# A change to a kernel

A Trainium2 kernel in raw Bass. Each change is traced through the code before it is run; then its result is given, and at the end why.

## The inputs

From the reference program:

~~~python
D_MODEL = 1024
BATCH = 1
SEQ = 128
DEPTH = 4
DEC_BATCH = 1
DEC_SEQ = 128
PAST_LEN = 128
GRID_W = 64
N_MIXERS = 3
N_POOL_LAYERS = (DEPTH + 2) // 3
N_ATTN_LAYERS = (DEPTH + 1) // 3
N_FOURIER_LAYERS = DEPTH // 3
POOL_WINDOWS = (2, 4, 8, 16)
POOL_GROUPS = 4
POOL_CH = D_MODEL // POOL_GROUPS
HEAD_DIM = 64
N_HEADS = D_MODEL // HEAD_DIM
WIN_ROWS = 8
WIN_COLS = 16
FOURIER_GROUPS = 4
N_EXPERTS = 16
N_EXPERT_GROUPS = 4
EXPERTS_PER_GROUP = N_EXPERTS // N_EXPERT_GROUPS
TOP_K = 2
D_EXPERT = 512
EPS = 1e-6
ATTN_SCALE = HEAD_DIM ** -0.5
kernel_name = 'hybrid_pool_natten_fourier_moe_dit_step'
_drawn_inputs = setup_inputs
def setup_inputs(seed: int = 0) -> dict:
    key = jax.random.key(seed)
    kk = jax.random.split(key, 24)
    D = D_MODEL
    def nrm(k, shape, s):
        return jax.random.normal(k, shape, jnp.float32) * s
    return {
        'x_prompt': nrm(kk[0], (BATCH, SEQ, D), 1.0),
        'x_sample': nrm(kk[1], (DEC_BATCH, DEC_SEQ, D), 1.0),
        'cache_k': nrm(kk[2], (DEC_BATCH, N_ATTN_LAYERS, PAST_LEN, N_HEADS, HEAD_DIM), 1.0),
        'cache_v': nrm(kk[3], (DEC_BATCH, N_ATTN_LAYERS, PAST_LEN, N_HEADS, HEAD_DIM), 1.0),
        'c': nrm(kk[4], (DEC_BATCH, D), 1.0),
        'c_ctx': nrm(kk[5], (D,), 1.0),
        'ada_w': nrm(kk[6], (DEPTH, D, 6 * D), 0.5 * D ** -0.5),
        'ada_b': nrm(kk[7], (DEPTH, 6 * D), 0.01),
        'norm1_g': 1.0 + nrm(kk[8], (DEPTH, D), 0.1),
        'norm2_g': 1.0 + nrm(kk[9], (DEPTH, D), 0.1),
        'pool_w': nrm(kk[10], (N_POOL_LAYERS, POOL_GROUPS, POOL_CH, POOL_CH), POOL_CH ** -0.5),
        'pool_scale': 1.0 + nrm(kk[11], (N_POOL_LAYERS, D), 0.1),
        'attn_wqkv': nrm(kk[12], (N_ATTN_LAYERS, D, 3 * D), D ** -0.5),
        'attn_wo': nrm(kk[13], (N_ATTN_LAYERS, D, D), D ** -0.5),
        'attn_rpb': nrm(kk[14], (N_ATTN_LAYERS, N_HEADS, 2 * WIN_ROWS - 1, 2 * WIN_COLS - 1), 0.1),
        'fourier_w': nrm(kk[15], (N_FOURIER_LAYERS, D, D), D ** -0.5),
        'router_w': nrm(kk[16], (D, N_EXPERTS), D ** -0.5),
        'router_b': nrm(kk[17], (N_EXPERTS,), 0.01),
        'moe_w_gate': nrm(kk[18], (DEPTH, N_EXPERTS, D, D_EXPERT), D ** -0.5),
        'moe_w_up': nrm(kk[19], (DEPTH, N_EXPERTS, D, D_EXPERT), D ** -0.5),
        'moe_w_down': nrm(kk[20], (DEPTH, N_EXPERTS, D_EXPERT, D), D_EXPERT ** -0.5),
        'final_norm_g': 1.0 + nrm(kk[21], (D,), 0.1),
    }
def setup_inputs(seed=0):
    import zlib
    import numpy as np
    out = dict(_drawn_inputs(seed))
    spreads = {}
    factors = {}
    for name, (base, spread) in spreads.items():
        noise = np.random.default_rng([zlib.crc32(name.encode()), seed]).standard_normal(out[name].shape)
        drawn = base * np.exp(spread * noise) if base else spread * noise
        out[name] = __import__('jax').numpy.asarray(drawn.astype(out[name].dtype))
    for name, factor in factors.items():
        out[name] = (out[name] * factor).astype(out[name].dtype)
    return out
~~~

## The kernel

This version passes the check below. Parts that the changes do not touch are left out, as marked.

~~~python
from contextlib import ExitStack
import numpy as np
import concourse.bass as bass
from concourse import mybir
F32 = mybir.dt.float32
F32R = mybir.dt.float32r
I32 = mybir.dt.int32
ALU = mybir.AluOpType
ACT = mybir.ActivationFunctionType
AX_X = mybir.AxisListType.X
P = 128
D = 1024
DB = D // P
SEQ = 128
NSEQ = 2
T = NSEQ * SEQ
DEPTH = 4
HEADS = 16
HD = 64
PAIRS = HEADS // 2
E = 16
GROUP = 4
NG = E // GROUP
F = 512
FB = F // P
SLOTS = 64
MAX_ROUNDS = T // SLOTS
EPS = 1e-6
SCALE = HD ** -0.5
GRID_W = 64
WIN_ROWS, WIN_COLS = 8, 16
MASKED = -8e30
KINDS = [l % 3 for l in range(DEPTH)]
HALF = D // 2
RING = 12
UNIT = 2048
THIRDS = 3
ADA_UNITS = DB
def ada_units(t):
    return [("ada", t, b) for b in range(ADA_UNITS)]
def matrix_units(name, c):
    return [(name, c, h) for h in range(2)]
BEFORE_EXPERTS = [
    ada_units(0) + [("pool", 0, 0)] + ada_units(1) + ada_units(2) + ada_units(3)[:4],
    ada_units(3)[4:] + matrix_units("qkv", 0) + matrix_units("qkv", 2) + ada_units(4)
    + matrix_units("qkv", 4) + ada_units(5) + matrix_units("qkv", 1) + ada_units(6)[:4] + matrix_units("qkv", 3) + ada_units(6)[4:]
    + matrix_units("qkv", 5) + ada_units(7) + matrix_units("wo", 0) + ada_units(8)[:4] + matrix_units("wo", 1) + ada_units(8)[4:],
    ada_units(9) + matrix_units("four", 0) + ada_units(10)[:4] + matrix_units("four", 1) + ada_units(10)[4:],
    ada_units(11)[:4] + [("pool", 1, 0)] + ada_units(11)[4:],
]
FILLS = {1: (3, [4, 5, 8, 8]), 2: (9, [0, 1, 5, 5]), 3: (11, [0, 1, 3, 4])}
GROUP_UNITS = [
    (kind, e, h)
    for block, e in (("gu", 0), ("gu", 1), ("dn", 0), ("gu", 2), ("gu", 3), ("dn", 1), ("dn", 2), ("dn", 3))
    for kind, h in ([("gate", 0), ("up", 0), ("gate", 1), ("up", 1)] if block == "gu" else [("dn", 0), ("dn", 1)])
]
NU = len(GROUP_UNITS)
AT_IN_GROUP = {u: i for i, u in enumerate(GROUP_UNITS)}
LAYER_UNITS = NG * NU
SIDES = [{0: "spare", 7: "rows", 9: "channels"}] + [
    {0: "spare", 1: "gates", 2: "turned", 3: "behind", 7: "rows", 9: "channels"}] * (DEPTH - 1)
SIDE_UNITS = [{GROUP_UNITS[i]: side for i, side in of.items()} for of in SIDES]
RING_UNITS = [[i for i in range(NU) if i not in of] for of in SIDES]
SIDES_BEFORE = [sum(len(of) for of in SIDES[:l]) for l in range(DEPTH + 1)]
AHEAD_OF_SIDES = 8
def side_landed(side, l):
    return 16 * sum(1 for of in SIDES[:l + 1] if side in of.values())
UNIT_AT, EXPERTS_AT, FIRST_OF_LAYER = {}, [], []
_n = 0
for _l in range(DEPTH):
    FIRST_OF_LAYER.append(_n)
    for _u in BEFORE_EXPERTS[_l]:
        UNIT_AT[_u] = _n
        _n += 1
    EXPERTS_AT.append(_n)
    _n += LAYER_UNITS
def place(u, l):
    v = u - EXPERTS_AT[l]
    return u - SIDES_BEFORE[l] - sum(1 for i in SIDES[l] if i < v)
def place_later(u, l):
    return u - SIDES_BEFORE[l + 1]
USE_OF = {}
for _l in range(DEPTH):
    for _u in range(FIRST_OF_LAYER[_l], EXPERTS_AT[_l] + NU):
        if _u - EXPERTS_AT[_l] not in SIDES[_l]:
            USE_OF[place(_u, _l)] = _u
    for _u in range(EXPERTS_AT[_l] + NU, EXPERTS_AT[_l] + LAYER_UNITS):
        USE_OF[place_later(_u, _l)] = _u
B_GU, B_T, B_Y, B_G, B_ACC = 0, 1, 2, 3, 4
B_ADA = B_G
TURNED_BANKS = [B_T, B_Y, B_G]
DOWN_BANKS = [B_G, B_Y]
ACTS = 3
GATES_W = 2 * GROUP
# ... lines 95 to 101 stand in the diff
TURNED_BEFORE = [n - (n > 4) for n in range(2 * DEPTH)]
GROWN_BY = {3 * l + c: 2 * l + c for l in range(DEPTH) for c in (1, 2)}
C_IDENT, C_TRI, C_ONES, C_IOTA, C_SEL = 0, 128, 256, 384, 512
C_LIMITS, C_BEFORE, C_THRESH, C_PARTS, C_END = 1024, 1027, 1043, 1083, 1099
VALS = NSEQ * NG + NSEQ
def host_constants():
    i = np.arange(P)
    base = np.zeros((P, C_END), np.float32)
    base[:, C_IDENT:C_IDENT + P] = np.eye(P)
    base[:, C_TRI:C_TRI + P] = i[:, None] < i[None, :]
    base[:, C_ONES:C_ONES + P] = 1.0
    base[:, C_IOTA:C_IOTA + P] = (i % SLOTS)[None, :]
    sel = np.zeros((P, 4, P), np.float32)
    for s in range(NSEQ):
        for j in range(2):
            sel[32 * j + s, 2 * s + j, :] = 1.0
            sel[64 + 32 * j + s, s, 64 * j:64 * (j + 1)] = 1.0
    base[:, C_SEL:C_SEL + 4 * P] = sel.reshape(P, 4 * P)
    base[:, C_LIMITS:C_LIMITS + 3] = SLOTS * np.arange(1, 4)[None, :]
    j = np.arange(GROUP)
    base[:, C_BEFORE:C_BEFORE + 16] = (j[None, :] < j[:, None]).reshape(1, 16)
    base[:, C_THRESH:C_THRESH + 4 * VALS] = np.concatenate([np.tile(j - 1, NSEQ * NG), np.tile(j - 2, NSEQ)])[None, :]
    base[:, C_PARTS:C_PARTS + E] = i[:, None] % 32 == np.arange(E)[None, :]
    pool = np.zeros((P, 4, P), np.float32)
    for g, win in enumerate((2, 4, 8, 16)):
        lo = np.clip(i - win // 2, 0, SEQ)
        hi = np.clip(i - win // 2 + win, 0, SEQ)
        inside = (i[:, None] >= lo[None, :]) & (i[:, None] < hi[None, :])
        pool[:, g, :] = inside / (hi - lo)[None, :] - np.eye(P)
    attn = np.zeros((P, 2, P), np.float32)
    cq = i % GRID_W
    start = np.clip(cq - WIN_COLS // 2, 0, GRID_W - WIN_COLS)
    ok = (cq[None, :] >= start[:, None]) & (cq[None, :] < start[:, None] + WIN_COLS)
    attn[:, 0, :] = np.where(ok, 0.0, MASKED)
    attn[i, 1, (i // GRID_W) * GRID_W + GRID_W - 1 - cq] = 1.0
    four = np.zeros((P, P + 2 * 512), np.float32)
    half = SEQ // 2
    wn = 2 * np.pi * np.outer(i, i) / SEQ
    four[:, 0:half + 1] = np.cos(wn[:, 0:half + 1]) / np.sqrt(SEQ)
    four[:, half + 1:SEQ] = -np.sin(wn[:, 1:half]) / np.sqrt(SEQ)
    c = np.arange(256)
    wc = 2 * np.pi * np.outer(c, c) / 256
    both = np.concatenate([np.cos(wc), np.sin(wc)], axis=1) / 16.0
    four[:, P:P + 1024] = both.reshape(2, P, 512).transpose(1, 0, 2).reshape(P, 1024)
    return {"k_base": base, "k_pool": pool.reshape(P, 512), "k_attn": attn.reshape(P, 256), "k_four": four}
def landed(at, l, base):
    return base * 32 + (16 * (at // RING + 1) - 128 * l)
def used(u, l, base):
    return base * NU + (u + 1 - LAYER_UNITS * l)
def build(nc, x_prompt, x_sample, cache_k, cache_v, c, c_ctx, ada_w, ada_b, norm1_g, norm2_g, pool_w,
          pool_scale, attn_wqkv, attn_wo, attn_rpb, fourier_w, router_w, router_b, moe_w_gate, moe_w_up,
          moe_w_down, final_norm_g, k_base, k_pool, k_attn, k_four,
          y_prompt, y_sample, new_cache_k, new_cache_v):
    ctx = ExitStack()
    with ctx:
        def sb(name, shape, dt=F32, stack=ctx):
            return stack.enter_context(nc.sbuf_tensor(name, shape, dt))
        def sem(name):
            return ctx.enter_context(nc.semaphore(name))
        x = sb("x", [P, NSEQ, D])
        ring = sb("ring", [P, RING, UNIT])
        const = sb("const", [P, C_END])
        mods = sb("mods", [P, DEPTH, 6 * DB, NSEQ])
        amul = sb("amul", [P, DEPTH, 2, DB, NSEQ])
        vecs = sb("vecs", [P, 80])
        cact = sb("cact", [P, DB, 32])
        rw = sb("rw", [P, DB, 32])
        rb = sb("rb", [P, E])
        gb = sb("gb", [P, NSEQ, D])
        bias = gb.rearrange("p s (h k) -> p (s h) k", k=P)
        y = gb[:, 0, :].rearrange("p (s d) -> p s d", s=NSEQ)
        acts = gb[:, 1, 0:ACTS * FB * SLOTS].rearrange("p (a j c) -> p a j c", a=ACTS, j=FB)
        g2x = sb("g2x", [P, NSEQ, HALF])
        grow = sb("grow", [P, 2, 512])
        rows = sb("rows", [P, 512])
        adabr = sb("adabr", [P, 2, 512])
        ssq = sb("ssq", [P, NSEQ, 4])
        ss = sb("ss", [P, NSEQ])
# ... lines 180 to 202 left out
        ident = const[:, C_IDENT:C_IDENT + P]
        tri = const[:, C_TRI:C_TRI + P]
        ones = const[:, C_ONES:C_ONES + P]
        iota = const[:, C_IOTA:C_IOTA + SLOTS]
        limits = const[:, C_LIMITS:C_LIMITS + 3]
        before = const[:, C_BEFORE:C_BEFORE + 16]
        thresh = const[:, C_THRESH:C_THRESH + 4 * VALS].rearrange("p (n e) -> p n e", e=GROUP)
        parts = const[:, C_PARTS:C_PARTS + E]
# ... lines 211 to 272 left out
        psr = {0: psr_first, DEPTH - 1: grow[:, (DEPTH - 1) % 2, :]}
# ... lines 274 to 276 left out
        ps = ctx.enter_context(nc.psum_tensor("ps", [P, 8, 512], F32))
# ... lines 278 to 295 left out
        s_mod = sem("s_mod")
# ... lines 297 to 299 left out
        s_bc2 = sem("s_bc2")
        s_g2x = sem("s_g2x")
# ... lines 302 to 337 left out
        s_f2 = sem("s_f2")
        s_f2a = sem("s_f2a")
# ... lines 340 to 379 left out
        SUM_BANKS = [0, 1, 2, B_ACC + 2]
        SPECTRUM_BANKS = [4, 5, 7, 6]
        COS, SIN = SEQ // 2 + 1, SEQ // 2 - 1
# ... lines 383 to 387 left out
        def _(sp):
# ... lines 389 to 453 left out
            for s in range(NSEQ):
                for r in range(2):
                    sp.wait_ge(s_yo, 2 * s + r + 1)
                    cols = slice(r * HALF, (r + 1) * HALF)
                    sp.dma_start((y_prompt, y_sample)[s][0][:, cols], x[:, s, cols]).then_inc(s_out, 16)
            sp.wait_ge(s_out, 64)
        @block.gpsimd
        def _(pool):
            def ada_bias(t):
                if t >= 2:
                    pool.wait_ge(s_rows, t - 1)
                l, cc = t // THIRDS, t % THIRDS
                for j in range(4):
                    at = cc * UNIT + j * 512
# ... lines 468 to 490 left out
            pool.wait_ge(s_bias, 32)
            pool.dma_start(ck[:, :], cache_k[0, 0].rearrange("m h d -> m (h d)")).then_inc(s_ck, 16)
            pool.dma_start(cv[:, :], cache_v[0, 0].rearrange("m h d -> m (h d)")).then_inc(s_ck, 16)
            pool.dma_start(kattn[:, :, :].rearrange("p a t -> p (a t)"), k_attn).then_inc(s_ck, 16)
            for t in range(4, 6):
                ada_bias(t)
            pool.wait_ge(s_hp, 12)
            for r in range(2):
                for kr in range(2):
                    src = bass.AP(tensor=bias_dram.tensor, offset=(kr - r + 1) * P,
                                  ap=[[1, GRID_W], [3 * P, HEADS], [1, GRID_W]])
                    pool.dma_start(braw[r * GRID_W:(r + 1) * GRID_W, :, kr * GRID_W:(kr + 1) * GRID_W], src).then_inc(s_bias, 16)
            ada_bias(6)
            ada_bias(7)
            pool.wait_ge(s_ja, EMPTIED_BY[K_TURN1][0])
            pool.dma_start(new_cache_k[0, 0].rearrange("m h d -> m (h d)"), knew[:, :]).then_inc(s_kv, 16)
            pool.dma_start(new_cache_v[0, 0].rearrange("m h d -> m (h d)"), vtok[:, 0, :]).then_inc(s_kv, 16)
            for t in range(8, 10):
                ada_bias(t)
            pool.wait_ge(s_kv, 32)
            pool.wait_ge(s_behind, 1)
            pool.dma_start(kfour[:, :], k_four).then_inc(s_kc, 16)
            pool_scale_rows(1)
            ada_bias(10)
            ada_bias(11)
            pool.wait_ge(s_behind, 2)
            pool.dma_start(kpool[:, :, :].rearrange("p g t -> p (g t)"), k_pool).then_inc(s_kc, 16)
            pool.wait_ge(s_behind, DEPTH - 1)
            pool.dma_start(gain[:, :], final_norm_g.partition_broadcast(P)).then_inc(s_kc, 16)
        @block.scalar
        def _(ac):
            ac.dma_start(vrow[0:8, :], c_ctx.rearrange("(b p) -> b p", p=P)).then_inc(s_vec_in, 16)
            ac.dma_start(vrow[8:16, :], c.rearrange("a (b p) -> (a b) p", p=P)).then_inc(s_vec_in, 16)
            ac.dma_start(const[:, :], k_base).then_inc(s_vec_in, 16)
            ac.dma_start(vrow[16:48, :], norm1_g.rearrange("l (b p) -> (l b) p", p=P)).then_inc(s_vec_in, 16)
            ac.dma_start(vrow[48:80, :], norm2_g.rearrange("l (b p) -> (l b) p", p=P)).then_inc(s_vec_in, 16)
            ac.dma_start(x[:, 0, :], x_prompt[0]).then_inc(s_x_in, 16)
            ac.dma_start(x[:, 1, :], x_sample[0]).then_inc(s_x_in, 16)
            ac.wait_ge(s_zero, 4)
            ac.dma_start(rw[:, :, 0:E], router_w.rearrange("(b p) e -> p b e", p=P)).then_inc(s_rw_in, 16)
            ac.dma_start(rb[:, :], router_b.partition_broadcast(P)).then_inc(s_rw_in, 16)
            ac.wait_ge(s_vecs, 1)
            nc.scalar.activation(cact[:, :, 0:NSEQ], cond.rearrange("p (s b) -> p b s", s=NSEQ), ACT.Silu).then_inc(s_cact, 1)
            def square(src, s, i, at, wide):
                nc.scalar.activation(xh[:, s, at:at + wide], src, ACT.Square, accum_out=ssq[:, s, i:i + 1]).then_inc(s_sq, 1)
            def normed_rows(n, src):
                ac.wait_ge(s_ms, n + 1)
                nc.scalar.activation(rt[:, :], ms[:, :], ACT.Sqrt).then_inc(s_rt, 1)
                if n == 2 * DEPTH:
                    return
                ac.wait_ge(s_rs, n + 1)
                for r in range(2):
                    nc.scalar.activation(xh[:, 0, r * HALF:(r + 1) * HALF], src[r], ACT.Copy, scale=rs[:, 0:1]).then_inc(s_xha, 1)
            X_ROWS = [x[:, 0, r * HALF:(r + 1) * HALF] for r in range(2)]
            SUMS = [ps[:, B_ACC + r, :] for r in range(2)]
            def squares_of_sums(l, base):
                ac.wait_ge(s_cmb, base * 4)
                for r in range(2):
                    square(SUMS[r], 0, r, r * HALF, HALF)
                ac.wait_ge(s_xd, 2 * l - 1)
                square(x[:, 1, 0:HALF], 1, 0, 0, HALF)
            def new_rows():
                for r in range(2):
                    nc.scalar.activation(X_ROWS[r], SUMS[r], ACT.Copy).then_inc(s_xa, 1)
            def modulated(l, which, n):
                ac.wait_ge(s_mod, 3 * l + (1 if which == 0 else 3))
                for j in (0, 2):
                    ac.wait_ge(s_hp, 4 * TURNED_BEFORE[n] + j + 1)
                    for b in (2 * j, 2 * j + 1):
                        for s in range(NSEQ):
                            at = (b % 2) * T + s * SEQ
                            ins = nc.scalar.activation(hT[:, b, s * SEQ:(s + 1) * SEQ], ps[:, HT_BANKS[n % 2][j], at:at + SEQ],
                                                       ACT.Identity, scale=amul[:, l, which, b, s:s + 1],
                                                       bias=mods[:, l, 3 * which * DB + b, s:s + 1])
                    ins.then_inc(s_ha, 1)
            def first_gate_rows(l, s):
                for j in range(2):
                    ac.wait_ge(s_bc1, 4 * l + 2 * s + j + 1)
                    nc.scalar.activation(gb[:, s, j * HALF:(j + 1) * HALF], ps[:, GATE_BANKS[l][s][j], :],
# ... lines 570 to 576 stand in the diff
                    if KINDS[l] != 0:
                        second_gate_row(l, s)
            def mixer_pool(l):
                j = l // 3
                for g in (0, 2):
                    ac.wait_ge(s_z, 3 * j + g + 1)
                    nc.scalar.activation(ztok[:, g, :, :].rearrange("p s n -> p (s n)"), ps[:, B_ACC + g, :],
                                         ACT.Copy).then_inc(s_za, 1)
                gate_rows(l)
                for g in range(4):
                    ac.wait_ge(s_xr, XR_BEFORE[l] + g + 1)
                    for s in range(NSEQ):
                        square(x[:, s, g * 256:(g + 1) * 256], s, g, g * 256, 256)
            def projected(l):
                for i in range(4):
                    ac.wait_ge(s_xr, XR_BEFORE[l] + i + 1)
                    cc, s = i // 2, i % 2
                    square(x[:, s, cc * HALF:(cc + 1) * HALF], s, cc, cc * HALF, HALF)
            def attention(l, base):
                def empty(i, dst):
                    if i in CLOSES:
                        ac.wait_ge(s_used, used(UNIT_AT[("qkv", CLOSES[i], 1)], l, base))
                    else:
                        ac.wait_ge(s_job, JOB_DONE[i])
                    nc.scalar.activation(dst, ps[:, JOB_BANK[i], :], ACT.Copy).then_inc(s_ja, 1)
                def blocks(of, b, n):
                    return of[:, b:b + n, :].rearrange("p d t -> p (d t)")
                def exps(hp):
                    ac.wait_ge(s_max, hp + 1)
                    if hp >= 2:
                        ac.wait_ge(s_pt2, hp - 1)
                    for e in range(2):
                        for half, (a, b) in enumerate(((0, P), (P, 3 * P))):
                            nc.scalar.activation(soft[:, hp % 2, e, a:b], ps[:, 6 + e, a:b], ACT.Exp, scale=SCALE,
                                                 bias=mstat[:, hp % 2, 1, 2 * e + half:2 * e + half + 1],
                                                 accum_out=mstat[:, hp % 2, 2, 2 * e + half:2 * e + half + 1]
                                                 ).then_inc(s_exp, 1)
                def copy_turned(hp):
                    ac.wait_ge(s_pt2, hp + 1)
                    if hp >= 2:
                        ac.wait_ge(s_o, hp - 1)
                    nc.scalar.activation(pT[:, hp % 2, :, :], ps[:, 0:2, 0:3 * P], ACT.Copy).then_inc(s_pts, 1)
                empty(Q0, blocks(qT, 0, 2))
                empty(K0, blocks(kT, 0, 2))
                for n in range(2):
                    empty(CK_TURNS + n, blocks(ckT, 4 * n, 4))
                empty(K_TURN0, knew[:, 0:512])
                exps(0)
                empty(V0, vtok[:, 0, 0:512])
                copy_turned(0)
                exps(1)
                copy_turned(1)
                exps(2)
                empty(Q1A, blocks(qT, 4, 2))
                copy_turned(2)
                exps(3)
                copy_turned(3)
                empty(K1A, blocks(kT, 4, 2))
                exps(4)
                copy_turned(4)
                exps(5)
                empty(V1A, vtok[:, 0, 512:1024])
                copy_turned(5)
                empty(K_TURN1, knew[:, 512:1024])
                exps(6)
                copy_turned(6)
                exps(7)
                copy_turned(7)
                gate_rows(l)
                nc.scalar.preload_act_table(ACT.Sqrt)
                projected(l)
            def token_sums(l):
                ac.wait_ge(s_mod, 3 * l + 1)
                for j in range(0, 4, 2):
                    ac.wait_ge(s_f1, j + 1)
                    for b in (2 * j, 2 * j + 1):
                        for s in range(NSEQ):
                            at = (b % 2) * T + s * SEQ
                            ins = nc.scalar.activation(fsum[:, b, s * SEQ:(s + 1) * SEQ], ps[:, SUM_BANKS[j], at:at + SEQ],
                                                       ACT.Copy, scale=amul[:, l, 0, b, s:s + 1])
                    ins.then_inc(s_f1a, 1)
            def fourier(l):
                for i in range(4):
                    ac.wait_ge(s_f2, i + 1)
                    bank = ps[:, SPECTRUM_BANKS[i], :]
                    nc.scalar.activation(fsine[:, i, :, 0:SIN], bank[:, SINES_AT:512].rearrange("p (c n) -> p c n", n=SIN),
                                         ACT.Copy).then_inc(s_f2a, 1)
                    first = bank[:, 0:SINES_AT].rearrange("p (c n) -> p c n", n=COS)
                    for c in range(2 * NSEQ):
                        g, s = 2 * (i // 2) + c // NSEQ, c % NSEQ
                        ends = fT[:, 2 * g + i % 2, s * SEQ:(s + 1) * SEQ].rearrange("p (e n) -> p e n", e=2)[:, :, 0]
                        ins = nc.scalar.activation(ends, first[:, c, 0:COS:COS - 1], ACT.Copy)
                    ins.then_inc(s_f2a, 1)
                gate_rows(l)
                projected(l)
            def router(l):
# ... lines 673 to 675 left out
                def high(i):
                    ac.wait_ge(s_tok, 4 * l + i + 1)
                    m = (i % 2) * 64
                    nc.scalar.activation(h_hi[:, i // 2, :].rearrange("p (b m) -> p b m", b=DB)[:, :, m:m + 64],
                                         ps[:, TOKEN_BANKS[i], :].rearrange("p (m b) -> p b m", b=DB), ACT.Copy).then_inc(s_thi, 1)
# ... lines 681 to 687 left out
            def group(l, it, first):
# ... lines 689 to 691 left out
                for j in range(4):
                    ac.wait_ge(s_ga, it4 + (j + 1))
                    nc.scalar.activation(xg[:, 2 * j:2 * j + 2, :, :].rearrange("p b e s -> p (b e s)"),
                                         ps[:, (B_G, B_T)[j % 2], :], ACT.Copy).then_inc(s_xg, 1)
                def copy_gate_up(e):
                    ac.wait_ge(s_used, used(EXPERTS_AT[l] + AT_IN_GROUP[("up", e, 1)], l, it))
                    nc.scalar.activation(gu[:, :, :], ps[:, B_GU, :].rearrange("p (m j) -> p j m", j=FB),
                                         ACT.Copy).then_inc(s_guc, 1)
# ... lines 700 to 703 left out
                def high_y(e):
                    if e > 0 or not first:
                        ac.wait_ge(s_cmb, it4 + e)
                    for s in range(NSEQ):
                        ac.wait_ge(s_yf, it8 + (2 * e + s + 1))
                        nc.scalar.activation(y_hi[:, s, :], y[:, s, :], ACT.Copy).then_inc(s_yh, 1)
                copy_gate_up(0)
                for i in range(3):
                    n = min(3, GROUP * NSEQ - 3 * i)
                    ac.wait_ge(s_oht, it3 + (i + 1))
                    nc.scalar.activation(onehotT[:, 3 * i:3 * i + n, :].rearrange("p e t -> p (e t)"),
                                         ps[:, TURNED_BANKS[i], 0:n * TURNED_W], ACT.Copy).then_inc(s_ohs, 1)
# ... lines 716 to 763 left out
        def _(v):
            links = [0]
            def link(ins):
                links[0] += 1
                ins.then_inc(s_link, 1)
# ... lines 769 to 774 left out
            v.memset(grow[:, :, :], 0.0).then_inc(s_y, 2 * GROUP)
# ... lines 776 to 801 left out
            def modulated(l, which, n):
                v.wait_ge(s_mod, 3 * l + (1 if which == 0 else 3))
                for j in (1, 3):
                    v.wait_ge(s_hp, 4 * TURNED_BEFORE[n] + j + 1)
                    for b in (2 * j, 2 * j + 1):
                        for s in range(NSEQ):
                            at = (b % 2) * T + s * SEQ
                            ins = v.tensor_scalar(hT[:, b, s * SEQ:(s + 1) * SEQ], ps[:, HT_BANKS[n % 2][j], at:at + SEQ],
                                                  amul[:, l, which, b, s:s + 1], mods[:, l, 3 * which * DB + b, s:s + 1],
                                                  ALU.mult, ALU.add)
                    ins.then_inc(s_hd, 1)
            def ada_rows(t, l, base):
                v.wait_ge(s_used, used(UNIT_AT[("ada", t, ADA_UNITS - 1)], l, base))
                v.wait_ge(s_adab[t % 2], 64 * (t // 2 + 1))
                v.tensor_tensor(rows[:, :], ps[:, B_ADA, :], adabr[:, t % 2, :], ALU.add).then_inc(s_rows, 1)
                of, cc = t // THIRDS, t % THIRDS
                if cc > 0:
                    v.wait_ge(s_rows, t + 1)
                half = slice(0, 64) if cc == 1 else slice(64, 128)
                if cc == 1 and KINDS[of] == 0:
                    v.wait_ge(s_psr, 32 * (of // 3 + 1))
                    v.tensor_tensor(grow[half, of % 2, :], rows[half, :], psr[of][half, :], ALU.mult).then_inc(s_grow, 1)
                elif cc > 0:
                    v.tensor_copy(grow[half, of % 2, :], rows[half, :]).then_inc(s_grow, 1)
            def ada_begun(t, l, base):
                v.wait_ge(s_used, used(UNIT_AT[("ada", t, 3)], l, base))
                v.wait_ge(s_adab[t % 2], 64 * (t // 2 + 1))
                v.tensor_tensor(adabr[:, t % 2, :], ps[:, B_ADA, :], adabr[:, t % 2, :], ALU.add).then_inc(s_begun, 1)
                v.wait_ge(s_begun, 1)
            def ada_mods(t):
                of, cc = t // THIRDS, t % THIRDS
                v.wait_ge(s_adat, t + 1)
                ins = v.tensor_copy(mods[:, of, cc * 16:(cc + 1) * 16, :].rearrange("p (j m) s -> p j m s", j=4),
                                    ps[:, B_ADA, :].rearrange("p (m j r) -> p j m r", m=4, j=4)[:, :, :, 0:NSEQ])
                if cc == 1:
                    ins.then_inc(s_mod, 1)
                else:
                    link(ins)
                    which = cc // 2
                    gain = vecs[:, 16 + which * 32 + of * DB:16 + which * 32 + (of + 1) * DB]
                    v.scalar_tensor_tensor(amul[:, of, which, :, :], mods[:, of, (1 + 3 * which) * DB:(2 + 3 * which) * DB, :], 1.0,
                                           gain.unsqueeze(2).to_broadcast([P, DB, NSEQ]), ALU.add, ALU.mult).then_inc(s_mod, 1)
# ... lines 844 to 852 left out
            def pool_added(l):
                j = l // 3
                v.wait_ge(s_gb, 4 * (l + 1))
                for g in range(4):
                    v.wait_ge(s_pm, 4 * j + g + 1)
                    cols = slice(g * 256, (g + 1) * 256)
                    add_piece(ps[:, B_ACC + g, :].rearrange("p (s n) -> p s n", s=NSEQ), gb[:, :, cols],
                              x[:, :, cols])
            def projected(l, name, done_before, banks):
                for cc in range(2):
                    cols = slice(cc * HALF, (cc + 1) * HALF)
                    v.wait_ge(s_gb, 4 * l + 2)
                    v.wait_ge(s_out0, done_before + cc + 1)
                    add_piece(ps[:, banks[2 * cc], :], gb[:, 0, cols], x[:, 0, cols])
                    v.wait_ge(s_gb, 4 * l + 4)
                    v.wait_ge(s_used, used(UNIT_AT[(name, cc, 1)], l, bases[l]))
                    add_piece(ps[:, banks[2 * cc + 1], :], gb[:, 1, cols], x[:, 1, cols])
            def attention(l):
# ... lines 871 to 879 left out
                def bias_max(hp):
                    par = hp % 2
                    v.wait_ge(s_sc, hp + 1)
                    banks = ps[:, 6:8, 0:3 * P]
                    v.tensor_reduce(mstat[:, par, 0, 0:4:2], banks[:, :, 0:P], AX_X, ALU.max)
                    link(v.tensor_tensor(banks[:, :, P:2 * P], banks[:, :, P:2 * P], bias[:, 2 * hp:2 * hp + 2, :], ALU.add))
                    link(v.tensor_reduce(mstat[:, par, 0, 1:4:2], banks[:, :, P:3 * P], AX_X, ALU.max))
                    v.tensor_scalar(mstat[:, par, 1, :], mstat[:, par, 0, :], -SCALE, None, ALU.mult).then_inc(s_max, 1)
                def normalise(hp):
# ... lines 889 to 891 left out
                    for half, (a, b) in enumerate(((0, P), (P, 3 * P))):
                        r = mstat[:, par, 0, half:4:2].unsqueeze(2).to_broadcast([P, 2, b - a])
                        ins = v.tensor_tensor(soft[:, par, :, a:b], soft[:, par, :, a:b], r, ALU.mult)
                    ins.then_inc(s_prob, 1)
# ... lines 896 to 943 left out
            def token_sums(l):
                v.wait_ge(s_mod, 3 * l + 1)
                for j in range(1, 4, 2):
                    v.wait_ge(s_f1, j + 1)
                    for b in (2 * j, 2 * j + 1):
                        for s in range(NSEQ):
                            at = (b % 2) * T + s * SEQ
                            ins = v.tensor_scalar(fsum[:, b, s * SEQ:(s + 1) * SEQ], ps[:, SUM_BANKS[j], at:at + SEQ],
                                                  amul[:, l, 0, b, s:s + 1], None, ALU.mult)
                    ins.then_inc(s_f1d, 1)
# ... lines 954 to 957 left out
            def fourier(l):
                def spectrum(i):
# ... lines 960 to 962 left out
                    for c in range(2):
# ... lines 964 to 967 left out
                        ins = v.tensor_tensor(down, cosine, sine, ALU.subtract)
                    ins.then_inc(s_f2d, 1)
# ... lines 970 to 983 left out
            def router(l):
# ... lines 985 to 993 left out
                for i in range(3):
                    m = 3 - i
                    ins = v.tensor_tensor(r_pair[:, :, at:at + m], sel[:, :, i:i + 1].to_broadcast([P, NSEQ * NG, m]),
                                          sel[:, :, i + 1:4], ALU.add)
                    at += m
                link(ins)
# ... lines 1000 to 1025 left out
            def after_first_places(l):
# ... lines 1027 to 1030 left out
                for s in range(NSEQ):
                    ins = v.tensor_scalar(gx[:, :, s, :], r_w[:, s, :].rearrange("p (g e) -> p g e", g=NG),
                                          r_den[:, s:s + 1], None, ALU.mult)
                link(ins)
# ... lines 1035 to 1045 left out
            for l in range(DEPTH):
# ... lines 1047 to 1103 left out
                def gate_columns(group, count):
                    gate = gx[:, :, :, :].rearrange("p g s e -> p (g s e)")[:, bass.ds(group * 8, 8)].rearrange("p (s e) -> p s e", s=NSEQ)
                    cols = idg[:, :, SEQ:TURNED_W].rearrange("p s (e i) -> p s e i", i=2)
                    v.tensor_copy(cols[:, :, :, 0], gate).then_inc(s_idg, 1)
                    v.wait_ge(s_idg, count * 2 + (NSEQ - 1))
                    v.tensor_tensor(cols[:, :, :, 1], gate, cols[:, :, :, 0].bitcast(F32), ALU.subtract).then_inc(s_idg, 1)
                def group(it, k_next, first):
# ... lines 1111 to 1118 left out
                    def output(e):
                        v.wait_ge(s_used, used(EXPERTS_AT[l] + AT_IN_GROUP[("dn", e, 1)], l, it))
                        v.wait_ge(s_y, it8 + (2 * GROUP + 2 * e))
                        for s in range(NSEQ):
                            v.scalar_tensor_tensor(y[:, s, :], ps[:, DOWN_BANKS[e % 2], :], gslot[:, e:e + 1], g2x[:, s, :],
# ... lines 1124 to 1156 left out
                after_first_places(l)
                gate_columns(0, base + (l + 1))
                rounds_of(l)
                if l == 0:
                    ada_begun(3, 0, 0)
                v.wait_ge(s_g2x, 2 * (l + 1))
                group(v.snap(base + 0), 1, True)
                n = v.value_load(rounds[0:1, l:l + 1], min_val=1, max_val=MAX_ROUNDS)
                with v.Fori(1, n * NG) as k:
                    group(v.snap(base + k), v.snap(k + 1), False)
                bases.append(v.snap(base + n * NG))
            new_rows(DEPTH, bases[DEPTH])
            norm_chain(2 * DEPTH)
            v.wait_ge(s_kc, 64)
            for s in range(NSEQ):
                for r in range(2):
                    cols = slice(r * HALF, (r + 1) * HALF)
                    src = ps[:, B_ACC + r, :] if s == 0 else x[:, s, cols]
                    v.scalar_tensor_tensor(x[:, s, cols], src, rs[:, s:s + 1], gain[:, cols],
                                           ALU.mult, ALU.mult).then_inc(s_yo, 1)
        @block.tensor
        def _(pe):
            def unit(u, l, base):
                return passed(place(u, l), l, base)
            def passed(at, l, base):
                pe.wait_ge(s_slot[at % RING], landed(at, l, base))
                return ring[:, at % RING, :]
            def ada(t, a, b, l, base):
                if a == 0 and t > 0:
                    pe.wait_ge(s_mod, t)
                for i in range(a, b):
                    w = unit(UNIT_AT[("ada", t, i)], l, base)
                    for j in range(4):
                        mm = pe.matmul(ps[32 * j:32 * (j + 1), B_ADA, :], cact[:, i, :], w[:, j * 512:(j + 1) * 512],
                                       start=(i == 0 or (t, i) == (3, 4)), stop=(i == ADA_UNITS - 1 or (t, i) == (3, 3)))
                    mm.then_inc(s_used, 1)
            def fill(l, part, base):
                t, ends = FILLS[l]
                ada(t, ends[part], ends[part + 1], l, base)
            def keep_busy(n):
                for i in range(n):
                    pe.transpose(ps[:, 2, (i % 4) * P:(i % 4 + 1) * P], ident, ident)
            def ada_turn(t):
                pe.wait_ge(s_rows, t + 1)
                for m in range(4):
                    mm = pe.transpose(ps[:, B_ADA, m * P:(m + 1) * P], rows[:, m * P:(m + 1) * P], ident)
                mm.then_inc(s_adat, 1)
            def normed(n, between=None):
                for j in range(4):
                    if j % 2 == 0:
                        pe.wait_ge(s_xha, 2 * n + j // 2 + 1)
                        pe.wait_ge(s_xhd, 2 * n + j // 2 + 1)
                    if j == 3:
                        if between is not None:
                            between()
                        if n % 2 == 0 and n > 0:
                            pe.wait_ge(s_xd, n)
                    for b in (2 * j, 2 * j + 1):
                        for s in range(NSEQ):
                            at = (b % 2) * T + s * SEQ
                            mm = pe.transpose(ps[:, HT_BANKS[n % 2][j], at:at + SEQ], xh[:, s, b * P:(b + 1) * P], ident)
                    mm.then_inc(s_hp, 1)
            def sums_out(l):
                if l > 0:
                    pe.wait_ge(s_xa, 2 * l)
                    pe.wait_ge(s_xd, 2 * l)
            def whole_h(n):
                pe.wait_ge(s_ha, 2 * TURNED_BEFORE[n] + 2)
                pe.wait_ge(s_hd, 2 * TURNED_BEFORE[n] + 2)
            def first_gates(l, s):
                pe.wait_ge(s_grow, GROWN_BY[3 * l + 1])
                if s == 1:
                    pe.wait_ge(s_gb, 4 * l + 2)
                for j in range(2):
                    at = C_SEL + (2 * s + j) * P
                    pe.matmul(ps[:, GATE_BANKS[l][s][j], :], const[32 * j:32 * (j + 1), at:at + P], grow[32 * j:32 * (j + 1), l % 2, :],
                              start=True, stop=True).then_inc(s_bc1, 1)
            def second_gates(l, s):
# ... lines 1235 to 1251 stand in the diff
                j = l // 3
                whole_h(2 * l)
                sums_out(l)
                w = unit(UNIT_AT[("pool", j, 0)], l, base).rearrange("p (g b d) -> p g b d", g=4, b=2)
                for g in range(4):
                    for s in range(NSEQ):
                        for b in range(2):
                            mm = pe.matmul(ps[:, B_ACC + g, s * 256:(s + 1) * 256], hT[:, 2 * g + b, s * SEQ:(s + 1) * SEQ],
                                           w[:, g, b, :], start=(b == 0), stop=(b == 1))
                    mm.then_inc(s_used if g == 3 else s_z, 1)
            def pool_tokens(l):
                j = l // 3
                pe.wait_ge(s_kc, 16 if j == 0 else 48)
                for g in range(4):
                    if g % 2 == 0:
                        pe.wait_ge(s_za, 2 * j + g // 2 + 1)
                    else:
                        pe.wait_ge(s_zd, 2 * j + g // 2 + 1)
                    pe.matmul(ps[:, B_ACC + g, :], kpool[:, g, :], ztok[:, g, :, :].rearrange("p s n -> p (s n)"),
                              start=True, stop=True).then_inc(s_pm, 1)
            def project(l, base, name, src, banks, between=None):
                for cc in range(2):
                    if cc == 1 and between is not None:
                        between()
# ... lines 1276 to 1283 stand in the diff
                                mm = pe.matmul(ps[:, banks[2 * cc + s], :], src[4 * h + b][:, s * SEQ:(s + 1) * SEQ],
                                               w[:, b * 512:(b + 1) * 512], start=(h == 0 and b == 0), stop=(h == 1 and b == 3))
                        if s == 0:
                            mm.then_inc(s_out0, 1)
                        else:
                            mm.then_inc(s_used, 2)
            def attention(l, base):
                def room(i):
                    if i == 1:
                        sums_out(l)
                    k = bank_before(i)
                    if k is not None:
                        emptied(k)
                def emptied(k):
                    if JOBS[k] == "a":
                        pe.wait_ge(s_ja, EMPTIED_BY[k][0])
                    else:
                        pe.wait_ge(s_jd, EMPTIED_BY[k][1])
                def done(i, mm):
                    if i in CLOSES:
                        mm.then_inc(s_used, 2)
                    else:
                        mm.then_inc(s_job, 1)
                def weights(cc):
                    return [unit(UNIT_AT[("qkv", cc, h)], l, base) for h in range(2)]
                def by_channel(i, w, n):
                    room(i)
                    for d in range(2):
                        for b in range(DB):
                            at = (b % 4) * 512 + (2 * n + d) * P
                            mm = pe.matmul(ps[:, JOB_BANK[i], d * T:(d + 1) * T], w[b // 4][:, at:at + P], hT[:, b, :],
                                           start=(b == 0), stop=(b == DB - 1))
                    done(i, mm)
                def by_token(i, w, s):
                    room(i)
                    for b in range(DB):
                        at = (b % 4) * 512
                        mm = pe.matmul(ps[:, JOB_BANK[i], :], hT[:, b, s * SEQ:(s + 1) * SEQ], w[b // 4][:, at:at + 512],
                                       start=(b == 0), stop=(b == DB - 1))
                    done(i, mm)
                def turned(i, src):
                    room(i)
                    for n in range(4):
                        mm = pe.transpose(ps[:, JOB_BANK[i], n * P:(n + 1) * P], src[n], ident)
                    done(i, mm)
                def scores(hp):
                    if hp >= 1:
                        pe.wait_ge(s_exp, 4 * hp)
                    for i, (q, keys) in enumerate(((qT[:, hp, 0:SEQ], kT[:, hp, 0:SEQ]), (qT[:, hp, SEQ:T], kT[:, hp, SEQ:T]),
                                                   (qT[:, hp, SEQ:T], ckT[:, hp, :]))):
                        for e in range(2):
                            part = slice(e * HD, (e + 1) * HD)
                            mm = pe.matmul(ps[:, 6 + e, i * P:(i + 1) * P], q[part], keys[part], start=True, stop=True)
                    mm.then_inc(s_sc, 1)
                def turn(hp):
                    pe.wait_ge(s_prob, hp + 1)
                    if hp >= 1:
                        pe.wait_ge(s_pts, hp)
                    for e in range(2):
                        for i in range(3):
                            mm = pe.transpose(ps[:, e, i * P:(i + 1) * P], soft[:, hp % 2, e, i * P:(i + 1) * P], ident)
                    mm.then_inc(s_pt2, 1)
                def attend(hp):
                    pe.wait_ge(s_pts, hp + 1)
                    if hp >= 1:
                        pe.wait_ge(s_os, hp)
                    for i, (at, values) in enumerate(((0, vtok[:, 0, :]), (SEQ, vtok[:, 1, :]), (SEQ, cv[:, :]))):
                        for e in range(2):
                            cols = slice((2 * hp + e) * HD, (2 * hp + e + 1) * HD)
                            mm = pe.matmul(ps[e * HD:(e + 1) * HD, 2, at:at + SEQ], values[:, cols], pT[:, hp % 2, e, i * P:(i + 1) * P],
                                           start=(i < 2), stop=(i != 1))
                    mm.then_inc(s_o, 1)
                whole_h(2 * l)
                w = weights(0)
                by_channel(Q0, w, 0)
                by_channel(Q0 + 1, w, 1)
                w = weights(2)
                by_channel(K0, w, 0)
                by_channel(K0 + 1, w, 1)
# ... lines 1363 to 1436 left out
            def fourier(l, base):
# ... lines 1438 to 1454 left out
                for i in range(4):
                    pair, d = i // 2, i % 2
                    pe.wait_ge(s_f1s, pair + 1)
                    for part, (at, n, to) in enumerate(((0, COS, 0), (COS, SIN, SINES_AT))):
                        for b in range(2):
                            moving = fsum[:, 4 * pair + b:4 * pair + b + 3:2, :].rearrange("p g (s n) -> p g s n", s=NSEQ)[:, :, :, at:at + n]
                            mm = pe.matmul(ps[:, SPECTRUM_BANKS[i], to:to + 2 * NSEQ * n], chan[:, b, part, d * P:(d + 1) * P],
# ... lines 1462 to 1469 left out
            def router(l, base):
# ... lines 1471 to 1484 left out
                pe.wait_ge(s_g2x, 2 * l + 2)
# ... lines 1486 to 1515 left out
            for l in range(DEPTH):
                if l == 0:
                    ada(0, 0, ADA_UNITS, 0, 0)
                    ada_turn(0)
                    pe.wait_ge(s_mod, 1)
# ... lines 1521 to 1557 left out
                def group(it, g, first):
# ... lines 1559 to 1638 left out
                    def combine(e, it8, ago=0):
                        for s in range(NSEQ):
                            pe.wait_ge(s_y, it8 + (2 * GROUP * (1 - ago) + 2 * e + s + 1))
                            for of in (y_hi, y_lo):
                                for r in range(2):
                                    part = slice(r * SLOTS, (r + 1) * SLOTS)
                                    mm = pe.matmul(ps[:, B_ACC + 2 * s + r, :], onehotT[part, NSEQ * e + s, 0:SEQ],
                                                   of[part, s, :], start=False, stop=False, skip_group_check=True)
# ... lines 1647 to 1711 left out
~~~

## The check

Each version is built for the chip and then run in the instruction-level simulator with its race detector on. The run must end, and the outputs must be finite and agree with the reference within bounds. A version can fail by a data race, a semaphore race, a deadlock, NaN or inf, wrong values, a read of memory that it has not written, or a refusal by the build. The simulator fills memory that was never written with NaN and refuses most reads of bytes that still belong to an earlier tile.

## Change 1, to the kernel above

~~~diff
--- before.py
+++ after.py
@@ -95,7 +95,7 @@
 TURNED_W = SEQ + GATES_W
 HT_BANKS = [[0, 1, 2, B_ACC + 2], [B_ACC, B_ACC + 1, B_ACC + 2, B_ACC + 3]]
 B_PART, B_LOG, TOKEN_BANKS = 0, B_Y, [B_ACC, B_ACC + 1, B_ACC + 2, B_T]
-GATE_BANKS = [[(0, 1, 2), (0, 1, 1)], [(0, 1, 6), (0, 1, 7)], [(0, 1, 2), (0, 1, 2)], [(0, 1, 2), (0, 1, 1)]]
+GATE_BANKS = [[(0, 1, 2, 2), (0, 1, 1, 1)], [(0, 1, 6, 7), (0, 1, 2, 7)], [(0, 1, 2, 3), (0, 1, 2, 7)], [(0, 1, 2, 2), (0, 1, 1, 1)]]
 SQUARES = [2, 8, 3, 4, 3, 4, 3, 8, 3]
 SQUARES_BY = [sum(SQUARES[:n + 1]) for n in range(2 * DEPTH + 1)]
 PIECES = [1, 4, 2, 2, 2, 2, 2, 4, 2]
@@ -570,7 +570,10 @@
                                          ACT.Copy).then_inc(s_gb, 1)
             def second_gate_row(l, s):
                 ac.wait_ge(s_bc2, 2 * l + s + 1)
-                nc.scalar.activation(g2x[:, s, :], ps[:, GATE_BANKS[l][s][2], :], ACT.Copy).then_inc(s_g2x, 1)
+                for j in range(2):
+                    part = slice(64 * j, 64 * (j + 1))
+                    ins = nc.scalar.activation(g2x[part, s, :], ps[part, GATE_BANKS[l][s][2 + j], :], ACT.Copy)
+                ins.then_inc(s_g2x, 1)
             def gate_rows(l):
                 for s in range(NSEQ):
                     first_gate_rows(l, s)
@@ -1235,17 +1238,22 @@
                 pe.wait_ge(s_grow, GROWN_BY[3 * l + 2])
                 if KINDS[l] == 0:
                     pe.wait_ge(s_gb, 4 * l + 4)
+                    pe.matmul(ps[:, GATE_BANKS[l][s][2], :], const[64:128, C_SEL + s * P:C_SEL + (s + 1) * P], grow[64:128, l % 2, :],
+                              start=True, stop=True).then_inc(s_bc2, 1)
+                    return
                 elif s == 1:
                     pe.wait_ge(s_g2x, 2 * l + 1)
                 for j in range(2):
-                    rows32, cols = slice(64 + 32 * j, 96 + 32 * j), slice(64 * j, 64 * (j + 1))
-                    mm = pe.matmul(ps[cols, GATE_BANKS[l][s][2], :], const[rows32, C_SEL + s * P + 64 * j:C_SEL + s * P + 64 * (j + 1)],
+                    rows32 = slice(64 + 32 * j, 96 + 32 * j)
+                    mm = pe.matmul(ps[:, GATE_BANKS[l][s][2 + j], :], const[rows32, C_SEL + s * P:C_SEL + (s + 1) * P],
                                    grow[rows32, l % 2, :], start=True, stop=True)
                 mm.then_inc(s_bc2, 1)
             def gates(l, s):
                 pe.wait_ge(s_grow, GROWN_BY[3 * l + 2])
                 if s == 1:
                     pe.wait_ge(s_g2x, 2 * l + 1)
+                if B_ADA in GATE_BANKS[l][s]:
+                    pe.wait_ge(s_mod, 10)
                 first_gates(l, s)
                 second_gates(l, s)
             def mixer_pool(l, base):
@@ -1276,8 +1284,8 @@
                     for s in range(NSEQ):
                         if (cc, s) == (0, 1):
                             gates(l, 1)
-                        if cc == 1 and banks[2 * cc + s] == GATE_BANKS[l][s][2]:
-                            pe.wait_ge(s_g2x, 2 * l + s + 1)
+                        if cc == 1:
+                            pe.wait_ge(s_g2x, 2 * l + 2)
                         for h in range(2):
                             w = unit(UNIT_AT[(name, cc, h)], l, base)
                             for b in range(4):
~~~

### Trace

1. The diff, hunk by hunk.
- `GATE_BANKS` goes from three to four entries per (layer, sequence). Layers 0 and 3: (0,1,2,2), (0,1,1,1). Layer 1: (0,1,6,7), (0,1,2,7). Layer 2: (0,1,2,3), (0,1,2,7).
- `second_gate_row` (ScalarE): one 128-partition copy becomes two 64-partition copies, from entries 2 and 3. `s_g2x` rises once, on the second.
- `second_gates` (TensorE): pool layers get one K=64 matmul and an early return. The others get two K=32 matmuls, each 128 columns wide, into separate banks.
- `gates`: a new wait `s_mod >= 10` where `B_ADA` (bank 3) is in the tuple.
- `project`: at `cc == 1` the conditional wait becomes an unconditional `s_g2x >= 2*l + 2`.

2. Values, pool layers. `sel[64 + 32*j + s, s, 64*j:64*(j+1)] = 1.0`. For s=0, block 0 of rows 64..127 has row 64 set in columns 0..63 and row 96 set in columns 64..127. For s=1 these are rows 65 and 97 in block 1. Output partitions 0..63 therefore get grow row 64+s, and 64..127 get row 96+s, as the two old matmuls gave. The added zero products read grow rows that the old 32-row contractions also read, and `v.memset(grow[:, :, :], 0.0)` together with the `rows` copies writes all of 64..127. Both operands start at partition 64, the output starts at 0, and 512 fp32 fill exactly one bank. This is legal and the values are unchanged.

3. Values, other layers. With j=0 the operand is rows 64..95 of block s: columns 0..63 select row 64+s and columns 64..127 are zero. With j=1, rows 96..127 fill partitions 64..127 and leave zeros below. ScalarE reads `ps[part, GATE_BANKS[l][s][2 + j], :]`, partitions 0..63 from the first bank and 64..127 from the second. These are the nonzero halves. Both halves of `g2x` are written.

4. Do the two matmuls, in row tiles 64 and 96, collide in PSUM? The Trainium skill's PSUM page says that different row tiles may not access one bank at the same time. The pairs are (6,7), (2,7), (2,3), (2,7), all distinct. The first gates use row tiles 0 and 32 in banks 0 and 1, which are distinct again. In pool layers s=1 reuses bank 1, but `pe.wait_ge(s_gb, 4 * l + 4)` means ScalarE has already copied all first-gate rows. No shared bank remains.

5. Counts. `mm.then_inc(s_bc2, 1)` stays one per (l, s), and the pool matmul adds one before `return`, so `s_bc2 >= 2*l+s+1` still fits. The increment sits on the second matmul; the TensorE page states that MATMULs complete in program order. `s_g2x` also stays one per (l, s). Its increment is on the second copy, and ScalarE's queue is strict FIFO. Values after layers 0..3 are 2, 4, 6, 8, which match DVE's `2 * (l + 1)` and the router's `2 * l + 2`.

6. Layer 1, s=0, banks 6 and 7. Bank 7 is new here; its last user is scores(7), read by `exps(7)`. First gates write banks 0 and 1, which `copy_turned(7)` reads. That copy follows `exps(7)` on ScalarE, and it waits on the turn that PE makes only after `s_prob` 8. Whatever frees banks 0 and 1 for the first gates therefore also means that bank 7 was read. The exact line of `gates(1, 0)` is left out, but the earlier code needed this same ordering for banks 0 and 1.

7. Layer 1, s=1, banks 2 and 7. `gates` waits `s_g2x >= 3`, so both s=0 copies (banks 6 and 7) have finished. Bank 2 last held attend(7). Project block (0,0) precedes `gates(l, 1)` and contracts over `src[0..7]`, all head pairs, so the attention output must already have left bank 2 for SBUF. That closes bank 2 against attend.

8. Can the bank of projection block (0,0) or (0,1) be 7 or 2? The old layer 1 wrote bank 7 in `gates(1, 1)` between those two blocks, with no wait for either: `banks[0]` = 7 would have lost a result and `banks[1]` = 7 would have raced the copy. So neither is 7 in layer 1, and `gates(1, 0)` in bank 7 is also safe against block (0,0). If `banks[1]` were 6, the wait on `s_g2x` 3 covers it. At cc=1 the new wait 2*1+2 = 4 covers both copies, whatever the banks. The `banks` arguments are left out, so bank 2 in layer 1 and bank 7 in layer 2 cannot be excluded as cc=0 banks from printed calls. Banks 0 and 1 hold first gates and bank 3 holds ada, which leaves 4..7 as the natural four. Nothing printed contradicts that.

9. Layer 2, s=1. Bank 2 was used by s=0, and `s_g2x >= 5` frees it. Bank 7 was a spectrum bank; ScalarE and VectorE turn it into `fT`, and block (0,0) reads every `fT` block before `gates(2, 1)`. Bank 7 is therefore read out. At cc=1 the wait is `s_g2x >= 6`, again both copies.

10. Layer 2, s=0, bank 3: is it free of ada work? Ada(9) is the first stream of that layer, its eight units lying before `four` 0. `s_mod` rises once per `ada_mods(t)`, so 10 means t=0..9 are done and VectorE has read the turned rows of t=9 out of bank 3. The next user is ada(10), whose first four units lie between `four` 0 and `four` 1, which is the `between()` call at cc=1. Before it, `gates(2, 1)` waits `s_g2x >= 5`, raised after ScalarE's copy from bank 3. Both edges are present.

11. Can the new wait hang? It needs `ada_turn(9)` to be earlier on TensorE than `gates(2, 0)`, and `ada_mods(9)` on VectorE not to wait behind that gate. On VectorE, `projected(2)` cannot finish its cc=1 part before TensorE passes ada(10), which itself has `pe.wait_ge(s_mod, t)` with t=10; and `projected` has no hook inside it. So `ada_mods(9)` lies before `projected(2)`, whose first wait is `s_gb`. On TensorE the exact line of `ada_turn(9)` is left out. All of ada(9) is consumed before the `four` units, and the turn naturally follows it. The printed lines show no cycle, though they do not prove the placement.

12. Remaining neighbours. `keep_busy` writes bank 2; its calls are left out, but after cc=1 of `project` every `g2x` copy is complete. The wider wait at cc=1 depends only on `gates(l, 1)`, already issued at (0,1), and on ScalarE's `gate_rows`, issued before its `projected`. ScalarE does not wait for cc=1 before those copies, so no cycle arises. The 64-partition copies start at 0 and 64, with input and output on the same partitions.

13. Weighing. The riskiest access is the gate matmul in bank 3. It is closed before by `pe.wait_ge(s_mod, 10)` and after by `s_g2x >= 5` ahead of ada(10). The residual risks are the unseen place of `ada_turn(9)` (a hang) and the unseen cc=0 banks (a race). Values, counts and row tiles all hold. The forecast is a pass.

Verdict before the run: it passes the check (chance of passing: 82 in 100).

### Result

The version passed the check.

## Why change 1 passed

A near version failed with a data race:

~~~text
PsumBankConflict: PSUM bank conflict (core 0): Activation READ(ps) and the earlier PE WRITE(ps) both use PSUM bank 7, partitions 0-31, and nothing orders them: the earlier instruction is PE instruction #2393 and engine Activation is only synchronized with PE instructions through #2385.
Prior Instruction I-7949 :  PE Matmult out=[dt.float32@ps_set+3584:[[4096, 128], [1, 512]]] in=[dt.float32@grow_set+98304:[[1024, 32], [1, 512]], dt.float32@const_set+106016:[[1099, 32], [1, 128]]] start_tensor_calc=True stop_tensor_calc=True tile_size=(32, 128) tile_position=(96, 0)  update:S[s_bc2]++1
[cut]
~~~

From that version to this one:

~~~diff
--- before.py
+++ after.py
@@ -96,5 +96,5 @@
 HT_BANKS = [[0, 1, 2, B_ACC + 2], [B_ACC, B_ACC + 1, B_ACC + 2, B_ACC + 3]]
 B_PART, B_LOG, TOKEN_BANKS = 0, B_Y, [B_ACC, B_ACC + 1, B_ACC + 2, B_T]
-GATE_BANKS = [[(0, 1, 2, 2), (0, 1, 1, 1)], [(0, 1, 6, 7), (0, 1, 2, 7)], [(0, 1, 2, 7), (0, 1, 2, 7)], [(0, 1, 2, 2), (0, 1, 1, 1)]]
+GATE_BANKS = [[(0, 1, 2, 2), (0, 1, 1, 1)], [(0, 1, 6, 7), (0, 1, 2, 7)], [(0, 1, 2, 3), (0, 1, 2, 7)], [(0, 1, 2, 2), (0, 1, 1, 1)]]
 SQUARES = [2, 8, 3, 4, 3, 4, 3, 8, 3]
 SQUARES_BY = [sum(SQUARES[:n + 1]) for n in range(2 * DEPTH + 1)]
@@ -1253,4 +1253,6 @@
                 if s == 1:
                     pe.wait_ge(s_g2x, 2 * l + 1)
+                if B_ADA in GATE_BANKS[l][s]:
+                    pe.wait_ge(s_mod, 10)
                 first_gates(l, s)
                 second_gates(l, s)
~~~

The tightest place is layer 2, s=0, where the spectra have just used `SPECTRUM_BANKS = [4, 5, 7, 6]`. This version puts the second-gate halves there in banks 2 and 3, `(0, 1, 2, 3)`, so no spectrum bank is overwritten. Bank 3 is `B_ADA`, and `pe.wait_ge(s_mod, 10)` holds the gates until VectorE has read the turned rows of t=9.

The near version used `(0, 1, 2, 7)` without that wait. Its message fits: 3584 = 7*512 is bank 7; 98304 = 96*1024 is grow row 96, slot 0; 106016 = 96*1099 + 512 is `C_SEL` for s=0. A K=32 second gate in slot 0 is layer 2. The reader is likely `fourier`'s copy of spectrum i=2. Each spectrum has four matmuls, so the four of i=3 plus four gate matmuls would be the eight instructions #2386 to #2393. Waiting for `s_f2` shows ScalarE that the spectrum is written; it does not tell TensorE that it was read.

For s=1, ScalarE's reads of bank 7 are ordered (VectorE's rest on the `fT` argument of step 9): `pe.wait_ge(s_g2x, 2 * l + 1)` is met by a ScalarE copy in `gate_rows(l)`, after all spectrum copies on a queue the Trainium skill's PSUM page calls strict FIFO. The deciding rule, same-bank accesses by two engines must be ordered, is in that page and the message.

On a chip. No chip run of this version is shown, and a pass in the simulator leaves that open.

The trace in hindsight. Step 10 decided it: bank 3 is guarded by `pe.wait_ge(s_mod, 10)` before and `s_g2x` 5 after; ten increments, one per `ada_mods(t)`, do cover t=0..9. Step 9 named bank 7 as a spectrum bank and closed it for s=1 through `fT`; the `s_g2x` 5 wait also orders ScalarE's reads. Steps 6, 8, 10, 11 and 12 rested partly on left-out lines: the `gates(1, 0)` call, the `banks` arguments, the `between` call, the place of `ada_turn(9)` and the `keep_busy` calls. The pass settles, for the simulator, the doubts about a hang in step 11 and about cc=0 banks in step 8.

To carry over. When a gate output moves to another PSUM bank, find that bank's last reader on every engine and the wait that tells TensorE the read is done. A wait that tells the reader the data was written does not order a later overwrite.
